# A change to a kernel

A Trainium2 kernel in raw Bass. Each change is traced through the code before it is run; then its result is given, and at the end why.

## The inputs

From the reference program:

~~~python
D_MODEL = 1024
BATCH = 1
SEQ = 512
DEPTH = 1
DEC_BATCH = 1
DEC_SEQ = 1024
PAST_LEN = 128
D_MIX = D_MODEL
A_WIDTH = D_MIX // 2
B_WIDTH = D_MIX - A_WIDTH
CHUNK = 128
A_HEADS = 4
A_HEAD_DIM = A_WIDTH // A_HEADS
POOL_WINDOWS = (2, 4, 8, 16)
B_GROUPS = len(POOL_WINDOWS)
B_GROUP_DIM = B_WIDTH // B_GROUPS
N_GROUPS = 4
EXPERTS_PER_GROUP = 8
N_EXPERTS = N_GROUPS * EXPERTS_PER_GROUP
TOP_K = 2
D_EXPERT = D_MODEL // 2
ROW_BLOCK = 128
N_MOD = 6
LN_EPS = 1e-5
ALPHA = (2.0 * DEPTH) ** 0.25
BETA = (8.0 * DEPTH) ** -0.25
kernel_name = "hybrid_sgu_pool_hmoe_encoder"
_drawn_inputs = setup_inputs
def setup_inputs(seed: int = 0) -> dict:
    key = jax.random.key(seed)
    ks = jax.random.split(key, 26)
    L = DEPTH
    def nrm(k, shape, s):
        return jax.random.normal(k, shape, jnp.float32) * s
    return {
        "x_prompt": nrm(ks[0], (BATCH, SEQ, D_MODEL), 1.0),
        "x_sample": nrm(ks[1], (DEC_BATCH, DEC_SEQ, D_MODEL), 1.0),
        "c_prompt": nrm(ks[2], (BATCH, D_MODEL), 1.0),
        "c_sample": nrm(ks[3], (DEC_BATCH, D_MODEL), 1.0),
        "w_ada": nrm(ks[4], (L, D_MODEL, N_MOD * D_MODEL), D_MODEL ** -0.5),
        "b_ada": nrm(ks[5], (L, N_MOD * D_MODEL), 0.02),
        "w_in": nrm(ks[6], (L, D_MODEL, 2 * A_WIDTH + B_WIDTH), D_MODEL ** -0.5),
        "v_norm_g": 1.0 + nrm(ks[7], (L, A_WIDTH), 0.02),
        "v_norm_b": nrm(ks[8], (L, A_WIDTH), 0.02),
        "w_spatial": nrm(ks[9], (L, A_HEADS, CHUNK, CHUNK), CHUNK ** -0.5),
        "b_spatial": 1.0 + nrm(ks[10], (L, A_HEADS, CHUNK), 0.1),
        "w_pool": nrm(ks[11], (L, B_GROUPS, B_GROUP_DIM, B_GROUP_DIM), B_GROUP_DIM ** -0.5),
        "pool_scale": 1.0 + nrm(ks[12], (L, B_WIDTH), 0.1),
        "w_out": nrm(ks[13], (L, D_MIX, D_MODEL), BETA * D_MIX ** -0.5),
        "ln1_g": 1.0 + nrm(ks[14], (L, D_MODEL), 0.02),
        "ln1_b": nrm(ks[15], (L, D_MODEL), 0.02),
        "w_route_group": nrm(ks[16], (L, D_MODEL, N_GROUPS), D_MODEL ** -0.5),
        "b_route_group": nrm(ks[17], (L, N_GROUPS), 0.01),
        "w_route_expert": nrm(ks[18], (L, D_MODEL, N_EXPERTS), D_MODEL ** -0.5),
        "b_route_expert": nrm(ks[19], (L, N_GROUPS, EXPERTS_PER_GROUP), 0.01),
        "w_gate_up": nrm(ks[20], (L, N_EXPERTS, D_MODEL, 2 * D_EXPERT), D_MODEL ** -0.5),
        "w_down": nrm(ks[21], (L, N_EXPERTS, D_EXPERT, D_MODEL), BETA * D_EXPERT ** -0.5),
        "ln2_g": 1.0 + nrm(ks[22], (L, D_MODEL), 0.02),
        "ln2_b": nrm(ks[23], (L, D_MODEL), 0.02),
    }
def setup_inputs(seed=0):
    import zlib
    import numpy as np
    out = dict(_drawn_inputs(seed))
    spreads = {}
    factors = {'v_norm_g': 5.944,
     'v_norm_b': 8.0,
     'b_route_group': 20.694,
     'b_route_expert': 13.566,
     'ln2_g': 7.961,
     'ln2_b': 8.214,
     'b_spatial': 3.036,
     'pool_scale': 2.76}
    for name, (base, spread) in spreads.items():
        noise = np.random.default_rng([zlib.crc32(name.encode()), seed]).standard_normal(out[name].shape)
        drawn = base * np.exp(spread * noise) if base else spread * noise
        out[name] = __import__('jax').numpy.asarray(drawn.astype(out[name].dtype))
    for name, factor in factors.items():
        out[name] = (out[name] * factor).astype(out[name].dtype)
    return out
~~~

## The kernel

This version passes the check below. Parts that the changes do not touch are left out, as marked.

~~~python
from contextlib import ExitStack
import concourse.bass as bass
from concourse import mybir
F32 = mybir.dt.float32
F32R = mybir.dt.float32r
I32 = mybir.dt.int32
ACT = mybir.ActivationFunctionType
ALU = mybir.AluOpType
AX = mybir.AxisListType
P = 128
D = 1024
KD = D // P
SEQS = (512, 1024)
T = sum(SEQS)
NT = T // P
# ... lines 16 to 19 left out
NG = 4
EPG = 8
NE = NG * EPG
# ... lines 23 to 78 left out
def encoder(nc, ins, outs):
    ctx = ExitStack()
    with ctx:
# ... lines 82 to 90 left out
            def take(self, name, shape, dt=F32):
                n = 4
                for s in shape[1:]:
                    n *= s
                t = nc.alloc_sbuf_tensor_at(name, list(shape), dt, offset=self.at)
                self.at += (n + 31) // 32 * 32
                assert self.at <= top, (name, self.at - top)
                return t
# ... lines 99 to 133 left out
        router_w = r.take("router_w", [P, KD, NG + NE])
        router_b = r.take("router_b", [P, NG + NE])
# ... lines 136 to 138 left out
        logits = r.take("logits", [P, NT, NG + NE])
# ... lines 140 to 145 left out
        ident = r.take("ident", [P, P])
# ... lines 147 to 161 left out
        PB0 = r.at
        pbuf = r.take("pbuf", [P, len(WINDOWS), PW])
        AB0 = r.at
        assert PB0 == C0 + 1312 + 40 * KB
        abuf = r.take("abuf", [P, len(WINDOWS), PW])
        SP0 = r.at
        w_spT = r.take("w_spT", [P, HEADS, P])
        s_off = r.take("s_off", [P, HEADS, P])
        mod_rows = [Region(r.at - 2 * KB + KB * s).take(f"mod_rows{s}", [P, ADA_N // 4]) for s in range(2)]
        w_pool = r.take("w_pool", [P, len(WINDOWS), P])
        c_in = r.take("c_in", [2 * KD, P])
        c_act = r.take("c_act", [2 * KD, P])
        col_rows = r.take("col_rows", [NCOL, P])
        cols = r.take("cols", [P, NCOL])
        mod = r.take("mod", [P, 2, CB])
        gain1 = r.take("gain1", [P, 2, KD])
        v_stat = r.take("v_stat", [P, 6])
        v_mv = r.take("v_mv", [P, 2])
        v_rstd = r.take("v_rstd", [P, 1])
        edge_i = r.take("edge_i", [P, EDGE])
        edge_w = r.take("edge_w", [P, 2, len(WINDOWS), EDGE])
# ... lines 183 to 188 stand in the diff
        z2_h = [r.take(f"z2_h{s}", [P, KD, P], F32R) for s in range(2)]
        z2_l = [r.take(f"z2_l{s}", [P, KD, P], F32R) for s in range(2)]
        g1b = r.take("g1b", [P, D])
        sc2b = r.take("sc2b", [P, D])
        sh2b = Region(PB0).take("sh2b", [P, D])
        ln_g = r.take("ln_g", [P, D])
        ln_b = r.take("ln_b", [P, D])
        w_mid = Region(W0).take("w_mid", [P, KD, 3, AW])
        w_col = Region(W0 + 48 * KB).take("w_col", [P, KD, 3, AW])
        def halves(t):
            return t[:].rearrange("p (a n) -> p a n", a=2)
        g1b, sc2b, sh2b = [[halves(b), w_col[:, 2 * j + 2:2 * j + 4, 1, :]] for j, b in enumerate((g1b, sc2b, sh2b))]
        ln_g2, ln_b2 = halves(ln_g), halves(ln_b)
        gain_tmp, squares1 = w_mid[:, 4:6, 1, :], w_mid[:, 6:8, 1, :]
        xr = Region(XS0).take("xr", [P, D])
        res = [w_col[:, 0:2, 1, :], halves(Region(V0).take("res", [P, D]))]
        h2 = Region(AB0).take("h2", [P, D])
        g2_rows = Region(AB0).take("g2_rows", [2, D])
        h2T = Region(SP0).take("h2T", [P, KD, P])
        r = Region(Z0 + 8 * KB)
        tri = r.take("tri", [P, P])
# ... lines 210 to 217 left out
        both = r.take("both", [P, 2, NE])
        earlier = r.take("earlier", [P, 2, NE])
# ... lines 220 to 222 left out
        g_b = r.take("g_b", [P, 2, NG])
# ... lines 224 to 265 left out
        g_a = r.take("g_a", [P, NT, NG])
# ... lines 267 to 316 left out
        ps = [ctx.enter_context(nc.psum_tensor(f"bank{b}", [P, 512], F32)) for b in range(8)]
        mod_d = nc.dram_tensor("mod_rows", (2, NMOD * D), F32).ap()
        h2_d = nc.dram_tensor("h2_rows", (1 + T, D), F32).ap()
        x1_d = nc.dram_tensor("x1_rows", (T, D), F32).ap()
        y_d = nc.dram_tensor("y_rows", (PAIRS, D), F32).ap()
        x_in = (ins["x_prompt"][0], ins["x_sample"][0])
        y_out = (outs[0][0], outs[1][0])
        def x_rows(q, t):
            return x_in[q][bass.ds((t - SEQ_TILES[q][0]) * P, P), :]
        def bcast(row, n):
            return row.to_broadcast([P, n])
        w_ada = ins["w_ada"][0].rearrange("(k p) n -> p k n", p=P)
        w_in = ins["w_in"][0].rearrange("(k p) n -> p k n", p=P)
        w_out = ins["w_out"][0].rearrange("(k p) n -> p k n", p=P)
        w_gu = ins["w_gate_up"][0].rearrange("e (k p) n -> e p k n", p=P)
        w_dn = ins["w_down"][0].rearrange("e (k p) n -> e p k n", p=P)
        S = {n: sem(n) for n in (
            "c_loaded rows_loaded small_loaded sp_rows_loaded wsp_loaded ident_made c_silu cT_made c_ready mod_init"
            " colsT_made cols_ready wspT_made wspT_ready rowsum_made rowsum_ready off_made off_ready"
            " edge_iota spl_ones"
            " x_loaded xT_made x0_ready x0_used ada_first ada_made mod_row mod_cols mod_made"
            " k_mod k_high k_low win_h_made win_l_made h_ready hT_h_made hT_l_made"
            " late_made late_row rows_added0 rows_added1 g2_loaded g2_made g2_row g2_added"
            " u_made u_gelu v_made v_gelu v_stats v_rs v_normed p_made p_copied p_kept s_made a_ready"
# ... lines 341 to 347 stand in the diff
            " y_idx y_scattered"
            " last_loaded y_half y_summed f_gated f_taken f_stats f_rstd_made f_gained f_ready f_diag f_summed f_copied f_stored"
            " dve_steps pool_steps dve_carrier pool_carrier sp_carrier"
        ).split()}
        ada_loaded = [sem(f"ada_loaded{s}") for s in range(ADA0_SLOTS)]
        win_loaded = [sem(f"win_loaded{s}") for s in range(WIN_SLOTS)]
        wout_loaded = [sem(f"wout_loaded{j}") for j in range(KD // 2)]
        gu_loaded = [sem(f"gu_loaded{c}") for c in range(4)]
        y_loaded = [sem(f"y_loaded{s}") for s in range(F_SLOTS)]
        x1_loaded = [sem(f"x1_loaded{g}") for g in range(2)]
        dn_loaded = [sem(f"dn_loaded{c}") for c in range(2)]
        def gu_slot(buf, e, c):
            n = (4 * e + c) % GU_SLOTS
            return buf[:, n, :, :] if isinstance(n, int) else buf[:, bass.ds(n, 1), :, :].rearrange("p a k n -> p (a k) n")
        def dn_slot(buf, e, c):
            n = (2 * e + c) % DN_SLOTS
            return buf[:, n, :, :] if isinstance(n, int) else buf[:, bass.ds(n, 1), :, :].rearrange("p a k n -> p (a k) n")
        def z_cols(pair, s):
            return z2T[:, Z_AT[pair], :, s * P:(s + 1) * P]
        def late_slot(n):
            return n % 2 if n < N_LATE - 1 else 0
        def late_by(i, where):
# ... lines 370 to 374 left out
        def _(sp):
# ... lines 376 to 435 left out
            for dst, src in ((router_w[:, :, 0:NG], ins["w_route_group"][0].rearrange("(k p) n -> p k n", p=P)),
                             (router_w[:, :, NG:NG + NE], ins["w_route_expert"][0].rearrange("(k p) n -> p k n", p=P)),
                             (router_b[:, 0:NG], bcast(ins["b_route_group"], NG)),
                             (router_b[:, NG:NG + NE], bcast(ins["b_route_expert"].rearrange("a g e -> a (g e)"), NE))):
# ... lines 440 to 526 left out
            def refill(i, first=False):
# ... lines 528 to 532 left out
                if first:
# ... lines 534 to 541 left out
                if not first:
# ... lines 543 to 548 left out
            refill(0, first=True)
# ... lines 550 to 557 left out
                load_x1(t)
            sp.wait_ge(S["gu_used"], 4 * n_blocks)
            sp.wait_ge(S["g2_added"], 16)
            for dst, src in ((g2b[0], mod_d[0:1, 5 * D:6 * D]), (g2b[1], mod_d[1:2, 5 * D:6 * D]),
                             (ln2_g, ins["ln2_g"]), (ln2_b, ins["ln2_b"])):
                sp.dma_start(dst[:], bcast(src, D)).then_inc(S["last_loaded"], 16)
            sp.wait_ge(S["y_scattered"], n_blocks * 16)
            for t in range(NT):
                s = t % F_SLOTS
                if t >= F_SLOTS:
                    sp.wait_ge(S["y_summed"], 2 * (t - F_SLOTS + 1))
                for part in ((slice(0, 512), slice(512, D)) if t == 0 else (slice(0, D),)):
                    sp.dma_start(y0[s][:, part], y_d[bass.ds(t * P, P), part]).then_inc(y_loaded[s] if part.start == 0 else S["y_half"], 16)
                    sp.dma_start(y1[s][:, part], y_d[bass.ds(T + t * P, P), part]).then_inc(y_loaded[s] if part.start == 0 else S["y_half"], 16)
                if 3 <= t < 6:
                    load_x1(2 * t)
                    load_x1(2 * t + 1)
        @block.gpsimd
        def _(pool):
            st = Steps(pool, S["pool_steps"], S["pool_carrier"])
            st.done(pool.memset(ident[:], 0.0))
            st.sync()
# ... lines 580 to 585 stand in the diff
            pool.memset(sp_l[:], 1.0).then_inc(S["spl_ones"], 1)
            def power(t):
                pool.wait_ge(S["v_stats"], t + 1)
                nc.gpsimd.tensor_tensor(v_rstd[:], v_mv[:, 1:2], half_neg[:], ALU.pow).then_inc(S["v_rs"], 1)
            def add_rows(i, where):
                if (i, where) in POINTS:
                    n = POINTS.index((i, where))
                    c = 2 * D + n * ADA_N
                    pool.wait_ge(S["late_row"], n + 1)
                    if n >= 2:
                        pool.wait_ge(S[f"rows_added{n % 2}"], 64 * (n // 2))
                    rows, w = (open_rows if n < N_OPEN else late_rows)[n % 2], ADA_N // 4
                    for j in range(4):
                        nc.gpsimd.dma_start(mod_d[:, c + j * w:c + (j + 1) * w], rows[32 * j:32 * j + 2, :], accum_op=ALU.add).then_inc(S[f"rows_added{n % 2}"], 16)
            def routing_consts():
                pool.wait_ge(S["z2_l_made"], 2)
                pool.memset(ones[:], 1.0).then_inc(S["rt_consts"], 1)
                pool.memset(earlier[:, 0, :], 0.0).then_inc(S["rt_consts"], 1)
                st.done(pool.memset(tri[:], 1.0))
                st.sync()
                nc.gpsimd.affine_select(out=tri[:], in_=tri[:], compare_op=ALU.is_gt, fill=0.0, base=0,
                                        pattern=[[1, P]], channel_multiplier=-1).then_inc(S["rt_consts"], 1)
# ... lines 608 to 634 left out
            def gather(i, first=False):
                if not first:
                    pool.wait_ge(S["gathered"], 16 * i)
                    pool.wait_ge(S["xgT_made"], i)
                nc.gpsimd.tensor_copy(g_idx[:], table_g[:, bass.ds(0 if first else column(i), 1)]).then_inc(S["idx_ready"], 1)
# ... lines 640 to 659 left out
            gather(0, first=True)
# ... lines 661 to 684 left out
        def _(act):
# ... lines 686 to 689 left out
            nc.scalar.activation(c_cols[:], c_ps, ACT.Copy).then_inc(S["c_ready"], 1)
            def copy_x0(b):
                first = 1 if b % 2 == 0 else 0
                nc.scalar.activation(h_raw[0][:, 4 * (b % 2) + first:4 * (b % 2) + 4, b // 2 * P:(b // 2 + 1) * P],
                                     ps[b][:, first * P:].rearrange("p (k m) -> p k m", k=4 - first), ACT.Copy).then_inc(S["x0_ready"], 1)
            def high_h(t):
                half = slice(t % 2 * P, (t % 2 + 1) * P)
                act.wait_ge(S["h_ready"], t - 1)
                nc.scalar.activation(hT_h[t // 2 % 2][:, :, half], h_raw[t // 2 % 2][:, :, half], ACT.Copy).then_inc(S["hT_h_made"], 1)
            def mod_row_out(k):
# ... lines 700 to 702 left out
                nc.scalar.activation(mod_rows[k % 2][0:98, :], ps[6 + k % 2][0:98, 0:ADA_N // 4], ACT.Copy).then_inc(S["mod_row"], 1)
            def high_win(k):
                act.wait_ge(win_loaded[k % WIN_SLOTS], 16 * (k // WIN_SLOTS + 1))
                for part in ((slice(0, AW), slice(AW, 3 * AW)) if k == 0 else (slice(0, 3 * AW),)):
                    nc.scalar.activation(win_h[:, k, part], win_raw[k % WIN_SLOTS][:, part], ACT.Copy).then_inc(S["win_h_made"], 1)
            def k_high(k):
                act.wait_ge(S["k_mod"], k + 1)
                nc.scalar.activation(hT_h[0][:, k, :], h_raw[0][:, k, :], ACT.Copy).then_inc(S["k_high"], 1)
            def open_row(n):
                act.wait_ge(S["ada_made"], KD + n + 1)
                nc.scalar.activation(open_rows[n][0:98, :], ps[6 + n][0:98, 0:ADA_N // 4], ACT.Copy).then_inc(S["late_row"], 1)
            mod_row_out(0)
            act.wait_ge(S["colsT_made"], 1)
            nc.scalar.activation(cols[:], ps[7][:, 0:NCOL], ACT.Copy).then_inc(S["cols_ready"], 1)
# ... lines 717 to 735 left out
            def row_out(i, where):
                if (i, where) in POINTS:
# ... lines 738 to 741 left out
                    nc.scalar.activation(late_rows[n % 2][0:98, :], ps[POINT_BANK[where]][0:98, 0:ADA_N // 4], ACT.Copy).then_inc(S["late_row"], 1)
# ... lines 743 to 750 left out
            def copy_p(i, b):
                act.wait_ge(S["p_made"], 2 * i + b + 1)
                act.wait_ge(S["p_kept"], i)
                nc.scalar.activation(pbuf[:, 2 * b:2 * b + 2, HALO:HALO + PT], ps[2 + b][:].rearrange("p (k m) -> p k m", k=2), ACT.Copy).then_inc(S["p_copied"], 1)
            def high_z(t, s, pair):
                if not (isinstance(t, int) and t < 2):
                    act.wait_ge(S["mix_made"], t - 1)
                nc.scalar.activation(z2_h[s][:], z_cols(pair, s), ACT.Copy).then_inc(S["z2_h_made"], 1)
            def high_wout(b):
                for j in range(KD // 2):
                    act.wait_ge(wout_loaded[j], 16 * (b + 1))
                    nc.scalar.activation(wout_h[:, 2 * j:2 * j + 2, 2 * b, :], wout_raw[:, 2 * j:2 * j + 2, 2 * b, :], ACT.Copy).then_inc(S["wout_h_made"], 1)
# ... lines 763 to 772 left out
            nc.scalar.activation(w_spT[:], ps[4][:].rearrange("p (h q) -> p h q", h=HEADS), ACT.Copy).then_inc(S["wspT_ready"], 1)
            act.wait_ge(S["rowsum_made"], 1)
            nc.scalar.activation(sp_r[0:1, :], ps[5][0:1, :], ACT.Copy, scale=-2.0).then_inc(S["rowsum_ready"], 1)
            for i in range(1, NP):
# ... lines 777 to 781 left out
                if i == 1:
                    act.wait_ge(S["off_made"], 1)
                    nc.scalar.activation(s_off[:], ps[4][:].rearrange("p (h q) -> p h q", h=HEADS), ACT.Copy).then_inc(S["off_ready"], 1)
# ... lines 785 to 791 left out
                    high_z(1, 1, 0)
                copy_p(i, 0)
                row_out(i, "p1")
                if i < NP - 1:
                    high_h(2 * i + 2)
                else:
                    high_wout(0)
                copy_p(i, 1)
                row_out(i, "p3")
                if i < NP - 1:
                    high_h(2 * i + 3)
                gelu_v(2 * i)
                if i == NP - 1:
                    high_wout(1)
                gelu_v(2 * i + 1)
            def square(t):
                act.wait_ge(S["shift_ready"], t + 1)
                nc.scalar.activation(squares1, res[t % 2], ACT.Square, bias=mv[:, 0:1], accum_out=stat[:, 1:2]).then_inc(S["res_normed"], 1)
            def copy_h2T(t):
                act.wait_ge(S["h2T_made"], t + 1)
                if t >= 1:
                    act.wait_ge(S["logit_made"], t)
# ... lines 814 to 819 stand in the diff
                    act.wait_ge(S["b_copied"], NP)
                    act.wait_ge(S["fb_copied"], 2)
                if t == 2:
                    copy_h2T(0)
                if t < NT - 2:
                    high_z(t + 2, t % 2, t // 2 + 1)
# ... lines 826 to 831 stand in the diff
            def high_dn(e, c):
                act.wait_ge(dn_loaded[c], 16 * (e + 1))
                nc.scalar.activation(dn_slot(dn_h, e, c), dn_slot(dn_raw, e, c), ACT.Copy).then_inc(S["dn_split_h"], 1)
            def silu(i):
                act.wait_ge(S["gu_used"], 4 * i + 4)
                if not (isinstance(i, int) and i == 0):
                    act.wait_ge(S["act_ready"], i)
                nc.scalar.activation(act_s[:], ps[0][:], ACT.Silu).then_inc(S["silu_made"], 1)
            def high_aT(i):
                act.wait_ge(S["aT_e_made"], i + 1)
                nc.scalar.activation(aT_h[:], ps[4][:].rearrange("p (k m) -> p k m", k=KE), ACT.Copy).then_inc(S["aT_h_made"], 1)
            def high_xT(i):
                act.wait_ge(S["xgT_made"], i + 1)
                for b in range(2):
                    last = nc.scalar.activation(xT_h[:, 4 * b:4 * b + 4, :], ps[2 + b][:].rearrange("p (k m) -> p k m", k=4), ACT.Copy)
                last.then_inc(S["xT_h_made"], 1)
            act.sem_inc(S["y_ready"], 1)
            def take_y(i):
                act.wait_ge(S["dn_used"], 2 * i + 2)
                act.wait_ge(S["y_scattered"], 16 * i + 16)
                for b in range(2):
                    last = nc.scalar.activation(y_sb[:, 512 * b:512 * (b + 1)], ps[5 + b][:], ACT.Copy)
# ... lines 854 to 867 left out
            for b in range(2):
                nc.scalar.activation(g2_rows[:, b * AW:(b + 1) * AW], ps[b][0:2, :], ACT.Copy).then_inc(S["g2_row"], 1)
# ... lines 870 to 876 left out
            def expert_block(i, first=False):
# ... lines 878 to 881 left out
                if first:
# ... lines 883 to 887 left out
                if first:
# ... lines 889 to 896 left out
            expert_block(0, first=True)
# ... lines 898 to 901 left out
            for t in range(NT):
                for c in range(2):
                    last = nc.scalar.activation(diag[:, c, t, :], ident[:], ACT.Copy, scale=wts[:, c, t:t + 1])
# ... lines 905 to 907 left out
            for b in range(2):
                nc.scalar.activation(last_h[:, 512 * b:512 * (b + 1)], ps[5 + b][:], ACT.Copy, scale=last_w[:, 0:1]).then_inc(S["w_act"], 1)
# ... lines 910 to 912 left out
            def f_copy(t):
                i = PE_TILES.index(t)
                for b in range(2):
                    act.wait_ge(S["f_summed"], 2 * i + b + 1)
                    nc.scalar.activation(fin[t][:, 512 * b:512 * (b + 1)], ps[2 * (t % F_BANKS) + b][:], ACT.Copy).then_inc(S["f_copied"], 1)
                act.wait_ge(S["f_copied"], 2 * i + 2)
                f_store(t)
            for t in range(NT):
                act.wait_ge(S["f_taken"], t + 1)
                nc.scalar.activation(f_mean[:, t:t + 1], f_sum[:, t:t + 1], ACT.Copy, scale=-1.0 / D).then_inc(S["f_stats"], 1)
                act.wait_ge(S["f_stats"], 2 * t + 1)
                nc.scalar.activation(squares[:], fin[t][:], ACT.Square, bias=f_mean[:, t:t + 1], accum_out=f_sqsum[:, t:t + 1]).then_inc(S["f_stats"], 1)
                if t >= 3 and t - 3 not in PE_TILES:
                    act.wait_ge(S["f_ready"], t - 2)
                    f_store(t - 3)
                if t - 1 in PE_TILES:
                    act.wait_ge(S["f_rstd_made"], t)
                    nc.scalar.activation(diag_r[:, PE_TILES.index(t - 1), :], ident[:], ACT.Copy, scale=f_rstd[:, t - 1:t]).then_inc(S["f_diag"], 1)
                if t - 2 in PE_TILES:
                    f_copy(t - 2)
            act.wait_ge(S["f_ready"], NT - 1 - len(PE_TILES))
            f_store(NT - 2)
            for b in range(2):
                act.wait_ge(S["f_ready"], NT - len(PE_TILES) + b)
                f_store(NT - 1, 512 * b, 512 * (b + 1))
            act.wait_ge(S["f_stored"], 16 * (NT + 1))
        @block.vector
        def _(dve):
            st = Steps(dve, S["dve_steps"], S["dve_carrier"])
            nv = nc.vector
# ... lines 943 to 948 stand in the diff
                st.done(nv.tensor_scalar(edge_w[:, 1, g, :], edge_i[:], -1.0, float(EDGE + w // 2), ALU.mult, ALU.add))
            st.sync()
            for g, w in enumerate(WINDOWS):
                st.done(nv.tensor_scalar(edge_w[:, 1, g, :], edge_w[:, 1, g, :], float(w), None, ALU.min))
            st.sync()
            st.done(nv.reciprocal(edge_w[:], edge_w[:]))
            st.sync()
            def high_gain(lo):
                st.done(nv.tensor_scalar(gain1[:, :, lo:lo + 1], mod[:, :, KD + lo:KD + lo + 1], 1.0, None, ALU.add))
                st.sync()
            def low_win(k):
                dve.wait_ge(S["win_h_made"], k + 2)
                part = slice(AW if k == 0 else 0, 3 * AW)
                nv.tensor_tensor(win_l[:, k, part], win_raw[k % WIN_SLOTS][:, part], win_h[:, k, part].bitcast(F32), ALU.subtract).then_inc(S["win_l_made"], 1)
            def low_win_u():
                dve.wait_ge(S["win_h_made"], 1)
                nv.tensor_tensor(win_l[:, 0, 0:AW], win_raw[0][:, 0:AW], win_h[:, 0, 0:AW].bitcast(F32), ALU.subtract).then_inc(S["x0_used"], 1)
            def modulate_k(pair, k, src):
                return nv.tensor_scalar(h_raw[pair][:, k, :], src, gain1[:, 0, k:k + 1], mod[:, 0, k:k + 1], ALU.mult, ALU.add)
            def mods(k):
                dve.wait_ge(S["mod_cols"], k + 1)
# ... lines 970 to 1043 left out
            def pool_p(i):
# ... lines 1045 to 1054 left out
                for e, here, first in ((0, i in FIRST_PAIRS, 0), (1, i in LAST_PAIRS, PT - EDGE)):
                    if here:
                        for g, w in enumerate(WINDOWS):
                            c = slice(first + HALO - w // 2, first + HALO - w // 2 + EDGE)
                            st.done(nv.tensor_tensor(abuf[:, g, c], abuf[:, g, c], edge_w[:, e, g, :], ALU.mult))
                        st.sync()
                        for g, w in enumerate(WINDOWS):
                            c = slice(first + HALO - w // 2, first + HALO - w // 2 + EDGE)
                            st.done(nv.tensor_tensor(abuf[:, g, c], abuf[:, g, c], pbuf[:, g, first + HALO:first + HALO + EDGE], ALU.subtract))
# ... lines 1064 to 1134 left out
                    dve.wait_ge(S["x1_stored"], 16 * (t - 1))
                for b in range(2):
                    st.done(nv.tensor_tensor(res[t % 2][:, b, :], ps[2 * (t % 2) + b][:], g1b[q][:, b, :], ALU.mult))
                st.sync()
                dve.wait_ge(S["xr_loaded"], 16 * (t + 1))
                nv.scalar_tensor_tensor(res[t % 2], halves(xr), ALPHA, res[t % 2], ALU.mult, ALU.add, accum_out=stat[:, 0:1]).then_inc(S["res_ready"], 1)
                dve.wait_ge(S["res_ready"], t + 1)
                nv.tensor_scalar(mv[:, 0:1], stat[:, 0:1], -1.0 / D, None, ALU.mult).then_inc(S["shift_ready"], 1)
            def h2_out(t, q):
                dve.wait_ge(S["res_normed"], t + 1)
                nv.tensor_scalar(mv[:, 1:2], stat[:, 1:2], 1.0 / D, EPS, ALU.mult, ALU.add).then_inc(S["var_ready"], 1)
                dve.wait_ge(S["shift_ready"], t + 1)
                if t >= 1:
                    dve.wait_ge(S["h2_stored"], 16 * t)
                    dve.wait_ge(S["h2T_made"], t)
                st.done(nv.scalar_tensor_tensor(halves(h2), res[t % 2], mv[:, 0:1], sc2b[q], ALU.add, ALU.mult))
                dve.wait_ge(S["rstd_ready"], t + 1)
                st.sync()
                nv.scalar_tensor_tensor(halves(h2), halves(h2), rstd[:, 0:1], sh2b[q], ALU.mult, ALU.add).then_inc(S["h2_ready"], 1)
            def x1_out(t):
                st.done(nv.scalar_tensor_tensor(res[t % 2], res[t % 2], mv[:, 0:1], ln_g2, ALU.add, ALU.mult))
                st.sync()
# ... lines 1157 to 1163 stand in the diff
                st.sync()
                step(nv.tensor_reduce(em[:], tmp, AX.X, ALU.max))
                step(nv.tensor_tensor(dst, tmp, em[:, :, None].to_broadcast([P, 2, n]), how))
            def select(j):
                a, b = 2 * j, 2 * j + 2
                G, E = logits[:, a:b, 0:NG], logits[:, a:b, NG:NG + NE]
                dve.wait_ge(S["logit_read"], b)
                if j >= 1:
                    dve.wait_ge(S["ranked"], j)
                    st.done(nv.tensor_tensor(earlier[:, 0, :], earlier[:, 1, :], both[:, 1, :], ALU.add))
                step(nv.tensor_reduce(gm[:], G, AX.X, ALU.max))
                first_max(g_b[:], g_b[:], gm, G, NG, ALU.not_equal)
                step(nv.scalar_tensor_tensor(e2[:].rearrange("p t (g e) -> p t g e", g=NG), g_b[:, :, :, None].to_broadcast([P, 2, NG, EPG]), -FAR,
                                             E.rearrange("p t (g e) -> p t g e", g=NG), ALU.mult, ALU.add))
                step(nv.tensor_reduce(v12[:, 0, a:b], e2[:], AX.X, ALU.max))
                first_max(oh[:, 0], e_t[:], v12[:, 0, a:b], e2[:], NE)
                step(nv.scalar_tensor_tensor(e2[:], oh[:, 0], -2 * FAR, e2[:], ALU.mult, ALU.add))
                step(nv.tensor_reduce(v12[:, 1, a:b], e2[:], AX.X, ALU.max))
                first_max(oh[:, 1], e_t[:], v12[:, 1, a:b], e2[:], NE)
                nv.tensor_tensor(both[:], oh[:, 0], oh[:, 1], ALU.add).then_inc(S["sel_ready"], 1)
                dve.wait_ge(S["sel_ready"], 2 * j + 1)
                nv.tensor_tensor(earlier[:, 1, :], earlier[:, 0, :], both[:, 0, :], ALU.add).then_inc(S["sel_ready"], 1)
# ... lines 1186 to 1259 left out
            step(nv.tensor_reduce(gmax[:], logits[:, :, 0:NG], AX.X, ALU.max))
            st.done(nv.tensor_tensor(g_a[:], logits[:, :, 0:NG], gmax[:, :, None].to_broadcast([P, NT, NG]), ALU.subtract))
# ... lines 1262 to 1309 left out
            def expert_block(i, first=False, second=False):
# ... lines 1311 to 1322 left out
                if first:
# ... lines 1324 to 1330 left out
            expert_block(0, first=True)
# ... lines 1332 to 1388 left out
        def _(pe):
            mm = nc.tensor.matmul
            def warm(bank, n):
                for _ in range(n):
                    mm(ps[bank][:, 0:P], ident[:], ident[:], start=True, stop=True)
            def three(out, lh, ll, rh, rl, start, stop):
                mm(out, lh, rh, start=start, stop=False)
                mm(out, lh, rl, start=False, stop=False)
                return mm(out, ll, rh, start=False, stop=stop)
            def transposes(t, banks, x):
                for k in range(KD):
                    last = nc.tensor.transpose(ps[banks + k // 4][:, (k % 4) * P:(k % 4 + 1) * P], x[:, k * P:(k + 1) * P], ident[:])
                last.then_inc(S["xT_made"], 1)
            def chunk(bank, j, part, k, s, start, stop):
                out, c = ps[bank + j // 2][:, j % 2 * PT:(j % 2 + 1) * PT], slice(part * AW + j * P, part * AW + (j + 1) * P)
                mm(out, win_h[:, k, c], hT_h[s][:, k, :], start=start, stop=False)
                mm(out, win_h[:, k, c], hT_l[s][:, k, :], start=False, stop=False)
                return mm(out, win_l[:, k, c], hT_h[s][:, k, :], start=False, stop=stop)
# ... lines 1407 to 1409 left out
            def ada0_mm(k):
# ... lines 1411 to 1420 left out
                for kk in range(KD):
                    for j in range(4):
                        last = mm(ps[6 + k % 2][32 * j:32 * j + 2, 0:w], c_cols[:, kk, :], ada0_raw[slot][:, kk, j * w:(j + 1) * w],
                                  start=kk == 0, stop=kk == KD - 1)
                last.then_inc(S["ada_made"], 1)
            def mod_columns(k):
                pe.wait_ge(S["mod_row"], k + 1)
                for a in range(2):
                    pick_rows = ident[0:98, :].rearrange("p (c a m) -> p a c m", c=2, a=2)[:, a, :, 0:2]
                    last = mm(ps[6 + k % 2][64 * a:64 * (a + 1), 0:4], mod_rows[k % 2][0:98, :], pick_rows, start=True, stop=True)
                last.then_inc(S["mod_cols"], 1)
            def next_pair(k, bank):
                if k == 0:
                    pe.wait_ge(S["x_loaded"], 64)
                for a, x in enumerate((xs, xs_b)):
                    last = nc.tensor.transpose(ps[bank][:, PT + a * P:PT + (a + 1) * P], x[:, k * P:(k + 1) * P], ident[:])
                if k >= KD - 2:
                    last.then_inc(S["xT_made"], 1)
            def late_mm(i, where):
                if (i, where) in POINTS:
# ... lines 1441 to 1443 left out
                    for kk in range(KD):
                        for j in range(4):
                            last = mm(ps[POINT_BANK[where]][32 * j:32 * j + 2, 0:w], c_cols[:, kk, :], ada_raw[slot][:, kk, j * w:(j + 1) * w],
                                      start=kk == 0, stop=kk == KD - 1)
                    last.then_inc(S["late_made"], 1)
            def spatial(i):
                pe.wait_ge(S["v_normed"], 2 * i + 2)
                for h in range(HEADS):
                    for a in range(2):
                        c = h % 2 * PT + a * P
                        last = mm(ps[4 + h // 2][:, c:c + P], v_sb[:, a, h * P:(h + 1) * P], w_spT[:, h, :], start=True, stop=True)
                last.then_inc(S["s_made"], 1)
            def spatial_weights(j):
                if j == 0:
                    pe.wait_ge(S["wsp_loaded"], 16)
                    pe.wait_ge(S["v_gelu"], 2)
                    for h in range(HEADS):
                        last = nc.tensor.transpose(ps[4][:, h * P:(h + 1) * P], w_spT[:, h, :], ident[:])
                    last.then_inc(S["wspT_made"], 1)
                elif j == 1:
                    pe.wait_ge(S["wspT_ready"], 1)
                    mm(ps[5][0:1, :], half_neg[:], w_spT[:].rearrange("p h q -> p (h q)"), start=True, stop=True).then_inc(S["rowsum_made"], 1)
                elif j == 2:
                    pe.wait_ge(S["rowsum_ready"], 1)
                    pe.wait_ge(S["sp_rows_loaded"], 32)
                    for h in range(HEADS):
                        last = mm(ps[4][:, h * P:(h + 1) * P], sp_l[:, h * P:(h + 1) * P], sp_r[:, h * P:(h + 1) * P], start=True, stop=True)
# ... lines 1471 to 1473 left out
            def w_pool_mm(i):
                pe.wait_ge(S["pooled"], i + 1)
                lo = pooled_from(i)
                for g, w in enumerate(WINDOWS):
                    c = g % 2 * PT + EDGE
                    last = mm(ps[6 + g // 2][:, c + lo:c + PT - EDGE], w_pool[:, g, :], abuf[:, g, lo + HALO - w // 2:PT - EDGE + HALO - w // 2], start=True, stop=True)
                last.then_inc(S["b_made"], 1)
            def edge_mm(bank):
                for g, w in enumerate(WINDOWS):
                    last = mm(ps[bank][:, g * EDGE:(g + 1) * EDGE], w_pool[:, g, :], abuf[:, g, PT - EDGE + HALO - w // 2:PT + HALO - w // 2], start=True, stop=True)
                last.then_inc(S["fb_made"], 1)
            pe.wait_ge(S["ident_made"], 1)
            pe.wait_ge(S["c_silu"], 1)
            nc.tensor.transpose(ps[4][:, 0:2 * KD], c_act[:], ident[0:2 * KD, 0:2 * KD]).then_inc(S["cT_made"], 1)
# ... lines 1488 to 1494 left out
            nc.tensor.transpose(ps[7][:, 0:NCOL], col_rows[:], ident[0:NCOL, 0:NCOL]).then_inc(S["colsT_made"], 1)
            transposes(1, 2, xs_b)
            mod_columns(0)
            for k in range(KD):
# ... lines 1499 to 1501 left out
                first, end = k == 0, k == KD - 1
                if first:
                    pe.wait_ge(S["x0_ready"], 3)
                for j in range(4):
                    last = chunk(0, j, 0, k, 0, first and j % 2 == 0, end and j % 2 == 1)
# ... lines 1507 to 1516 left out
                if first:
                    pe.wait_ge(S["win_l_made"], 1)
                for half in range(2):
                    last = v_part(half, k, 0, first, end)
                    if end:
                        last.then_inc(S["v_made"], 1)
                if first:
                    pe.wait_ge(S["x0_ready"], 4)
                for j in range(4):
                    last = chunk(2, j, 2, k, 0, first and j % 2 == 0, end and j % 2 == 1)
# ... lines 1527 to 1561 left out
                    last.then_inc(S["p_made"], 1)
                    pe.wait_ge(S["a_ready"], i)
                    late_mm(i, ("p1", "p3")[b])
                    if i < NP - 1:
                        t = 2 * i + 2 + b
                        pe.wait_ge(S["x_loaded"], 16 * (t + 1))
                        if b == 0:
                            pe.wait_ge(S["b_copied"], i)
                        else:
                            pe.wait_ge(S["h_ready"], t - 2)
                        transposes(t, 6, xs)
                for half in range(2):
                    pe.wait_ge(S["late_row"], late_by(i, ("p1", "p3")[half]))
                    for k in range(KD):
                        last = v_part(half, k, s, k == 0, k == KD - 1)
                    last.then_inc(S["v_made"], 1)
            def h2_transposes(t):
                pe.wait_ge(S["h2_ready"], t + 1)
                if not (isinstance(t, int) and t == 0):
                    pe.wait_ge(S["h2T_copied"], t)
                if t >= 3 and t % 2 == 1:
                    pe.wait_ge(S["rank_read"], (t - 1) // 2)
# ... lines 1584 to 1596 stand in the diff
                if b == 1:
                    last.then_inc(S["mix_made"], 1)
            def route(t):
                pe.wait_ge(S["h2T_copied"], t + 1)
# ... lines 1601 to 1608 stand in the diff
                pe.wait_ge(S["sel_ready"], 2 * j + 2)
                mm(out, tri[:], both[:].rearrange("p t e -> p (t e)"), start=True, stop=False)
                mm(out, ones[:], earlier[:].rearrange("p t e -> p (t e)"), start=False, stop=True).then_inc(S["ranked"], 1)
            def pick(j):
                for c in range(2):
                    for t in range(2):
                        pe.wait_ge(S["pick_ready"], 5 * j + 2 * c + t + 2)
                        last = mm(ps[7][:, 0:COLS], pick_in[:, c, t, :], pick_v[:, c, t, :], start=j + c + t == 0, stop=j == 5 and c + t == 2)
                last.then_inc(S["picked"], 1)
            def g2_part(n0, n1):
                pe.wait_ge(S["g2_loaded"], 32)
                pe.wait_ge(S["res_ready"], NT - 1)
                for n in range(n0, n1):
                    b, k = n // KD, n % KD
                    last = mm(ps[b][0:2, :], c_cols[:, k, :], g2_raw[b][:, k, :], start=k == 0, stop=k == KD - 1)
                if n1 == 2 * KD:
                    last.then_inc(S["g2_made"], 1)
            pe.wait_ge(S["u_gelu"], 2 * NP)
            for b in range(2):
                mix_half(0, b, first=True)
            spatial(NP - 1)
            pe.wait_ge(S["b_copied"], NP - 1)
            w_pool_mm(NP - 1)
            mix_half(1, 0)
            pe.wait_ge(S["b_copied"], NP)
# ... lines 1634 to 1644 stand in the diff
                    pick((t - 5) // 2)
                mix_half(t, 1)
                if t == 2:
                    pe.wait_ge(S["fb_copied"], 2)
                    route(0)
                h2_transposes(t - 1)
            g2_part(0, 1)
            rank(4)
            route(NT - 2)
            g2_part(1, 4)
            h2_transposes(NT - 1)
            g2_part(4, 5)
            route(NT - 1)
            pick(4)
            g2_part(5, 8)
            rank(5)
            pe.wait_ge(S["list_dve"], 1)
            mm(ps[5][0:NE, 0:EBLK], total[:], ones[:, 0:EBLK], start=True, stop=True).then_inc(S["list_pe"], 1)
            g2_part(8, 10)
            pick(5)
            pe.wait_ge(S["list_dve"], 2)
            mm(ps[5][0:TAB, 0:NE + 1], nblk_w[:], tri[0:NE, 0:NE + 1], start=True, stop=True).then_inc(S["list_pe"], 1)
            g2_part(10, 13)
            pe.wait_ge(S["list_dve"], 3)
            for v in range(2):
                last = mm(ps[5][0:1, v * TAB:(v + 1) * TAB], e_col[:, v:v + 1], ident[0:TAB, 0:TAB], start=True, stop=True)
            last.then_inc(S["list_pe"], 1)
            g2_part(13, 16)
            def x_transposes(i):
# ... lines 1674 to 1676 left out
                for k in range(KD):
                    last = nc.tensor.transpose(ps[2 + k // 4][:, (k % 4) * P:(k % 4 + 1) * P], xg[:, k * P:(k + 1) * P], ident[:])
# ... lines 1679 to 1694 left out
            def a_transposes_e(i):
# ... lines 1696 to 1698 left out
                for k in range(KE):
                    last = nc.tensor.transpose(ps[4][:, k * P:(k + 1) * P], act_s[:, k * P:(k + 1) * P], ident[:])
# ... lines 1701 to 1713 left out
            def down_last():
# ... lines 1715 to 1718 left out
                for b in range(2):
                    n = slice(512 * b, 512 * (b + 1))
                    for k in range(2):
                        mm(ps[5 + b][:], aT_h[:, k, :], w_h[:, k, n], start=k == 0, stop=False)
                        mm(ps[5 + b][:], aT_h[:, k, :], w_l[:, k, n], start=False, stop=False)
                pe.wait_ge(S["aT_l_made"], last_block + 1)
                for b in range(2):
                    n = slice(512 * b, 512 * (b + 1))
                    for k in range(2):
                        last = mm(ps[5 + b][:], aT_l[:, k, :], w_h[:, k, n], start=False, stop=False)
# ... lines 1729 to 1747 left out
            nc.tensor.transpose(ps[7][:, 0:P], row_sel[:], ident[:]).then_inc(S["list_pe"], 1)
            down(last_block, NE - 1, (1,))
            pe.wait_ge(S["list_dve"], 7)
            mm(ps[7][:, 0:2 * NT], row_selT[:], wts[:].rearrange("p c t -> p (c t)"), start=True, stop=True).then_inc(S["list_pe"], 1)
            pe.wait_ge(S["dn_split_l"], 2 * NE)
            pe.wait_ge(S["w_act"], 2)
            for t in range(NT):
# ... lines 1755 to 1758 left out
                for b in range(2):
# ... lines 1760 to 1762 left out
                    mm(ps[bank + b][:], diag[:, 0, t, :], y0[slot][:, n], start=True, stop=False)
                    mm(ps[bank + b][:], diag[:, 1, t, :], y1[slot][:, n], start=False, stop=False)
                    if t == 0:
                        pe.wait_ge(S["list_dve"], 9 + b)
                    mm(ps[bank + b][:], onehot[:, t, :], last_h[:, n], start=False, stop=False)
                    mm(ps[bank + b][:], onehot[:, t, :], last_l[:, n], start=False, stop=True).then_inc(S["y_summed"], 1)
            for i, t in enumerate(PE_TILES):
                pe.wait_ge(S["f_diag"], i + 1)
                pe.wait_ge(S["f_gained"], t + 1)
                for b in range(2):
                    n, out = slice(512 * b, 512 * (b + 1)), ps[2 * (t % F_BANKS) + b][:]
                    mm(out, ones_row[:], ln2_b[0:1, n], start=True, stop=False)
                    mm(out, diag_r[:, i, :], fin[t][:, n], start=False, stop=True).then_inc(S["f_summed"], 1)
# ... lines 1776 to 1793 left out
~~~

## The check

Each version is built for the chip and then run in the instruction-level simulator with its race detector on. The run must end, and the outputs must be finite and agree with the reference within bounds. A version can fail by a data race, a semaphore race, a deadlock, NaN or inf, wrong values, a read of memory that it has not written, or a refusal by the build. The simulator fills memory that was never written with NaN and refuses most reads of bytes that still belong to an earlier tile. The race detector takes semaphore waits and drains, with what follows from them, as order. Queue order serves between TensorE's matmuls and transposes, except in the row-tile case below; on another engine it does not order a compute instruction's write after an earlier compute instruction's read, whatever the distance. It also counts as data races, when nothing orders them, two engines on one PSUM bank and 32-partition quadrant, reads included; two matmuls from different row tiles of one tiling mode into one bank and quadrant; and two Pool instructions in which different Q7 cores both read or both write the same 16 partitions, the cores being counted from each operand's start partition. A wait on an engine's compute instruction covers its earlier compute instructions. Most reads of SBUF or PSUM bytes last written under another tensor's name are refused, padding included.

## Change 1, to the kernel above

~~~diff
--- before.py
+++ after.py
@@ -183,6 +183,8 @@
         stat = r.take("stat", [P, 2])
         mv = r.take("mv", [P, 2])
         rstd = r.take("rstd", [P, 1])
+        lT = r.take("lT", [P, P])
+        fold = r.take("fold", [P, NG + NE])
         assert C1 == C0 + 1312
         assert r.at <= TOP0
         r = Region(C1)
@@ -341,7 +343,7 @@
             " pooled b_made b_copied fb_made fb_copied"
             " mod2_loaded xr_loaded wout_h_made wout_l_made z2_h_made z2_l_made mix_made res_normed"
             " res_ready var_ready rstd_ready shift_ready x1_ready x1_stored h2_ready h2_stored h2T_made h2T_copied"
-            " logit_made logit_read"
+            " logit_made logit_read fold_made lT_zeroed lT_made lT_copied"
             " rt_consts sel_ready ranked rank_read pick_ready picked tab_ready eid_ready list_pe list_dve w_act"
             " idx_ready gathered xgT_made xT_h_made xT_l_made gu_split_h gu_split_l dn_split_h"
             " dn_split_l gu_used dn_used silu_made act_ready aT_e_made aT_h_made aT_l_made y_ready"
@@ -580,6 +582,7 @@
             nc.gpsimd.affine_select(out=ident[:], in_=ident[:], compare_op=ALU.not_equal, fill=1.0, base=0,
                                     pattern=[[-1, P]], channel_multiplier=1).then_inc(S["ident_made"], 1)
             st.done(pool.memset(half_neg[:], -0.5))
+            pool.memset(lT[:], 0.0).then_inc(S["lT_zeroed"], 1)
             nc.gpsimd.iota(edge_i[:], pattern=[[1, EDGE]], base=0, channel_multiplier=0,
                            allow_small_or_imprecise_dtypes=True).then_inc(S["edge_iota"], 1)
             pool.wait_ge(S["ada_made"], KD + N_OPEN)
@@ -814,6 +817,15 @@
                 for b in range(2):
                     last = nc.scalar.activation(h2T[:, 4 * b:4 * b + 4, :], ps[4 + b][:].rearrange("p (k m) -> p k m", k=4), ACT.Copy)
                 last.then_inc(S["h2T_copied"], 1)
+            def copy_lT(t):
+                act.wait_ge(S["lT_made"], t)
+                if t == 1:
+                    act.wait_ge(S["lT_zeroed"], 1)
+                else:
+                    act.wait_ge(S["logit_made"], t)
+                for g in range(2):
+                    last = nc.scalar.activation(lT[g * P // 2:g * P // 2 + NG + NE, :], ps[6][g * P // 2:g * P // 2 + NG + NE, 0:P], ACT.Copy)
+                last.then_inc(S["lT_copied"], 1)
             for t in range(NT):
                 if t == NT - 4:
                     act.wait_ge(S["a_ready"], NP)
@@ -826,6 +838,8 @@
                 if t >= 2:
                     copy_h2T(t - 1)
                 square(t)
+                if 2 <= t < NT - 1:
+                    copy_lT(t - 1)
             def high_gu(e, c):
                 act.wait_ge(gu_loaded[c], 16 * (e + 1))
                 nc.scalar.activation(gu_slot(gu_h, e, c), gu_slot(gu_raw, e, c), ACT.Copy).then_inc(S["gu_split_h"], 1)
@@ -943,6 +957,8 @@
             def step(ins):
                 st.done(ins)
                 st.sync()
+            dve.wait_ge(S["ident_made"], 1)
+            nv.tensor_tensor(fold[:], ident[:, 0:NG + NE], ident[:, P // 2:P // 2 + NG + NE], ALU.add).then_inc(S["fold_made"], 1)
             dve.wait_ge(S["edge_iota"], 1)
             for g, w in enumerate(WINDOWS):
                 st.done(nv.tensor_scalar(edge_w[:, 0, g, :], edge_i[:], float(w // 2), float(w), ALU.add, ALU.min))
@@ -1157,7 +1173,7 @@
                 nv.scalar_tensor_tensor(res[t % 2], res[t % 2], rstd[:, 0:1], ln_b2, ALU.mult, ALU.add).then_inc(S["x1_ready"], 1)
             def logits_out(t):
                 dve.wait_ge(S["logit_made"], t + 1)
-                nv.tensor_tensor(logits[:, t, :], ps[5 if t == NT - 1 else 6][:, 0:NG + NE], router_b[:], ALU.add).then_inc(S["logit_read"], 1)
+                nv.tensor_tensor(logits[:, t, :], ps[5][:, 0:NG + NE] if t == NT - 1 else ps[6][:, 2 * P:2 * P + NG + NE], router_b[:], ALU.add).then_inc(S["logit_read"], 1)
             def first_max(dst, tmp, mx, src, n, how=ALU.is_equal):
                 for a in range(2):
                     st.done(nv.scalar_tensor_tensor(tmp[:, a, :], src[:, a, :], mx[:, a:a + 1], rev[:, 0:n], ALU.is_ge, ALU.mult))
@@ -1584,13 +1600,15 @@
                 for k in range(KD):
                     last = nc.tensor.transpose(ps[4 + k // 4][:, (k % 4) * P:(k % 4 + 1) * P], h2[:, k * P:(k + 1) * P], ident[:])
                 last.then_inc(S["h2T_made"], 1)
-            def mix_half(t, b, first=False):
+            def mix_half(t, b, first=False, between=None):
                 s = t % 2
                 if b == 0:
                     pe.wait_ge(S["z2_l_made"], t + 1)
                     if t >= 2:
                         pe.wait_ge(S["res_ready"], t - 1)
                 for k in range(KD):
+                    if between is not None and k == KD // 2:
+                        route_parts(between)
                     if first:
                         pe.wait_ge(S["wout_l_made"], KD // 2 * b + k // 2 + 1)
                     last = three(ps[2 * s + b][:], z2_h[s][:, k, :], z2_l[s][:, k, :], wout_h[:, k, 2 * b, :], wout_l[:, k, 2 * b, :], k == 0, k == KD - 1)
@@ -1601,8 +1619,20 @@
                 if 1 <= t < NT - 1:
                     pe.wait_ge(S["logit_read"], t)
                 for k in range(KD):
-                    last = mm(ps[5 if t == NT - 1 else 6][:, 0:NG + NE], h2T[:, k, :], router_w[:, k, :], start=k == 0, stop=k == KD - 1)
+                    last = mm(ps[5][:, 0:NG + NE] if t == NT - 1 else ps[6][:, 2 * P:2 * P + NG + NE], h2T[:, k, :], router_w[:, k, :], start=k == 0, stop=k == KD - 1)
                 last.then_inc(S["logit_made"], 1)
+            def route_parts(t):
+                pe.wait_ge(S["h2T_copied"], t + 1)
+                pe.wait_ge(S["logit_read"], t)
+                for k in range(KD):
+                    g = k % 2 * P // 2
+                    last = mm(ps[6][g:g + NG + NE, 0:P], router_w[:, k, :], h2T[:, k, :], start=k < 2, stop=k >= KD - 2)
+                last.then_inc(S["lT_made"], 1)
+            def route_sum(t):
+                if t == 1:
+                    pe.wait_ge(S["fold_made"], 1)
+                pe.wait_ge(S["lT_copied"], t)
+                mm(ps[6][:, 2 * P:2 * P + NG + NE], lT[0:P // 2 + NG + NE, :], fold[0:P // 2 + NG + NE, :], start=True, stop=True).then_inc(S["logit_made"], 1)
             def rank(j):
                 out = ps[4][:, 0:2 * NE]
                 pe.wait_ge(S["h2T_copied"], min(2 * j + 3, NT))
@@ -1634,11 +1664,11 @@
             edge_mm(6)
             mix_half(1, 1)
             for t in range(2, NT):
-                mix_half(t, 0)
+                mix_half(t, 0, between=t - 2 if t >= 3 else None)
                 if t == 2:
                     h2_transposes(0)
                 else:
-                    route(t - 2)
+                    route_sum(t - 2)
                 if t >= 4 and t % 2 == 0:
                     rank(t // 2 - 2)
                 if t >= 5 and t % 2 == 1:
~~~

### Trace

1. The hunks, in order.
 - Region: `lT` [128,128] and `fold` [128,36] are taken after `rstd`.
 - Semaphores: `fold_made lT_zeroed lT_made lT_copied` are added.
 - Pool: a memset of `lT` to 0.
 - ACT: `copy_lT(t)` copies ps[6] into `lT`, called as `copy_lT(t - 1)` for 2 <= t < NT-1.
 - DVE: `fold` is built from two slices of `ident`. `logits_out` now reads ps[6] columns 256:292.
 - PE: `mix_half` gains `between`. `route` writes columns 256:292. `route_parts` and `route_sum` are new, and the loop uses them in place of `route(t - 2)`.

2. Space. `lT` takes 512 bytes and `fold` takes 144, padded to 160, so growth is 672 bytes. `assert C1 == C0 + 1312` names a mark that the two takes after `rstd` do not feed in any printed line. The bound `r.at <= TOP0` depends on left-out lines. The overlay from `Region(C1)` takes 8+8+4+4+4+4 = 32 KB, which ends before PB0 at C1 + 40 KB. `h2T` covers SP0 to SP0+4 KB, which is `w_spT` and `s_off`. `lT` lies beyond `edge_w`, `stat`, `mv` and `rstd`, and the last three are live in the same phase. No printed overlay reaches it.

3. Arithmetic. With P=128, `k % 2 * P // 2` is 0 or 64. Even k adds router_w[:,k,:].T @ h2T[:,k,:], shape [36,128], into rows 0:36; odd k adds into rows 64:100. `fold[p,j]` is 1 at p=j and at p=64+j for j<36; rows 36:64 are 0. `route_sum` contracts partitions 0:100, giving out[token,j] = lT[j,token] + lT[64+j,token], shape [128,36]. That is the full sum over eight k. Only the summation order changes, an fp32 rounding difference.

4. Could the contraction meet NaN in rows 36:64 of `lT`? ACT writes only 0:36 and 64:100. Pool's `memset(lT[:], 0.0)` covers all 128 rows. `copy_lT(1)` waits `lT_zeroed` >= 1 before its write, and PE waits `lT_copied`, so the memset is ordered before both. Zero rows times zero rows of `fold` give 0.

5. Are the two interleaved accumulation groups safe in one bank? Starts are k=0 (rows 0:36) and k=1 (rows 64:100). By the Trainium skill's PSUM page, a first matmul clears bits for the bank and the quadrants written: 36 rows from 0 touch quadrants 0 and 1, and 36 rows from 64 touch 2 and 3. k=1 therefore leaves the first group alone. Both contract 128 partitions, so there are no different row tiles. Output starts 0 and 64 are legal column tiles. The interruption of `mix_half` between k=3 and k=4 touches bank 6, while its own accumulation is in bank 2*s.

6. Bank 6 between engines, at t=3. PE `route_parts(1)` waits `h2T_copied` 2 and `logit_read` 1, so DVE has read tile 0's logits. ACT `copy_lT(1)` waits `lT_made` 1. PE `route_sum(1)` waits `lT_copied` 1 before it writes columns 256:292. DVE waits `logit_made` 2. At t=4, `route_parts(2)` waits `logit_read` 2. A middle trip, t=7: `route_parts(5)` waits `logit_read` 5, `copy_lT(5)` waits `lT_made` 5, `route_sum(5)` waits `lT_copied` 5. PE, ACT and DVE take turns, each behind a wait. `route(NT - 2)` still waits `logit_read` 10. `route(0)` follows `fb_copied` 2, as before. `pick` uses ps[7], `rank` uses ps[4], and `g2_part` uses ps[0] and ps[1].

7. Counts. NT=12. `between` is t-2 for t=3..11, so `route_parts` runs on 1..9, and `route_sum` likewise. `copy_lT` runs for t=2..10, on 1..9. `logit_made` is 1 after route(0), 2..10 after the sums, then 11 and 12. `lT_made` after tile t is t, and `lT_copied` after tile t is t. Each semaphore has one incrementing engine.

8. Reuse of `lT` and `h2T`. `copy_lT(2)` waits `logit_made` 2, which `route_sum(1)` raises after reading `lT`. `copy_h2T(t)` waits `logit_made` t; that now comes from `route_sum(t-1)`, and the earlier `route_parts(t-1)` on PE is covered by it. ACT's two copies in `copy_lT` are signalled by the second, which covers the first.

9. Could ACT's blocking inside `copy_lT` close a cycle? In iteration t, ACT stops until `route_parts(t-1)` in PE iteration t+1. PE needs `z2_l_made` t+2, `res_ready` t, `h2T_copied` t and `logit_read` t-1. `high_z(t+1)` was issued in ACT iteration t-1, and `copy_h2T(t-1)` comes earlier in iteration t. ACT's next iteration begins with `high_z(t+3)`, which needs `mix_made` t+2, or at the end with `copy_h2T(t)`, which needs `h2T_made` t+1. Both come later on PE than this point, so nothing PE needs lies behind the block. For t=10, `copy_lT(9)` needs `route_parts(9)` in PE iteration 11; `copy_h2T(10)` follows PE's last `h2_transposes(10)` in that iteration.

10. The opposite direction: `route_sum(t-2)` needs `copy_lT(t-2)`, which follows `square(t-1)`, which needs `shift_ready` t and hence DVE's residual for t-1. That residual needs `mix_made` t, given in PE iteration t-1. A DVE order with `logits_out(t-2)` before residual t-1 would close a cycle. The DVE loop is left out. Such an order would have made DVE idle for the next tile's mix, and no printed line shows it. The earlier placement of the `logit_read` wait, halfway through `mix_half(t,0)`, gives up no signal, since `mix_made` is raised only at b == 1.

11. New operands. The Pool memset is in SBUF. ACT reads PSUM and writes fp32 SBUF from partitions 0 and 64, both aligned starts for 36 rows. DVE's `fold` has both inputs starting at partition 0, behind `ident_made`; its one reader waits `fold_made` at t=1 and later sums follow on PE. On Pool, the memset sits after `half_neg`'s and before `iota`, which write different tensors. The DVE `fold` write shares nothing with its neighbours.

12. Weighing. No fault is visible. The riskiest new access is ACT's read of ps[6] beside PE and DVE use of that bank; `pe.wait_ge(S["lT_copied"], t)` and `pe.wait_ge(S["logit_read"], t)` close it. What remains is the unseen `TOP0` bound and the unseen DVE order. The forecast is a pass.

Verdict before the run: it passes the check (chance of passing: 84 in 100).

### Result

The version passed the check. It also gave the right result on a Trainium2 chip.

## Why change 1 passed

A near version failed with a data race:

~~~text
PsumBankConflict: PSUM bank conflict (core 0): DVE READ(bank6) and the earlier PE WRITE(bank6) both use PSUM bank 6, partitions 0-31, and nothing orders them: the earlier instruction is PE instruction #2486 and engine DVE is only synchronized with PE instructions through #2459.
Prior Instruction I-6818 :  PE Matmult out=[dt.float32@bank6_set:[[512, 36], [1, 128]]] in=[dt.float32@h2T_135_set+768:[[1024, 128], [1, 128]], dt.float32@router_w_74_set+216:[[288, 128], [1, 36]]] start_tensor_calc=False stop_tensor_calc=True tile_size=(128, 64) tile_position=(0, 0) 
[cut]
~~~

From that version to this one:

~~~diff
--- before.py
+++ after.py
@@ -1624,6 +1624,5 @@
             def route_parts(t):
                 pe.wait_ge(S["h2T_copied"], t + 1)
-                if t > 1:
-                    pe.wait_ge(S["lT_copied"], t - 1)
+                pe.wait_ge(S["logit_read"], t)
                 for k in range(KD):
                     g = k % 2 * P // 2
@@ -1634,5 +1633,4 @@
                     pe.wait_ge(S["fold_made"], 1)
                 pe.wait_ge(S["lT_copied"], t)
-                pe.wait_ge(S["logit_read"], t)
                 mm(ps[6][:, 2 * P:2 * P + NG + NE], lT[0:P // 2 + NG + NE, :], fold[0:P // 2 + NG + NE, :], start=True, stop=True).then_inc(S["logit_made"], 1)
             def rank(j):
~~~

The tightest place is PSUM bank 6. After change 1, `route_parts(t)` writes `ps[6][g:g + NG + NE, 0:P]` halfway through `mix_half`. DVE's `logits_out` reads the previous tile's sums from `ps[6][:, 2 * P:2 * P + NG + NE]`. The columns are disjoint, but the bank and quadrants are shared, and both the check and the Trainium skill's PSUM page count that as a conflict.

`pe.wait_ge(S["logit_read"], t)`, before the k loop in `route_parts`, closes it: DVE has finished tile t-1 before the first write. For t > 1 that read followed `route_sum(t - 1)`, which waited for `lT_copied`, so the same wait also covers ACT's read of the previous partials; for t = 1 it followed `route(0)`, and there are no earlier partials.

In place of that line the near version had `lT_copied` t-1, and only for t > 1, which says nothing of DVE's read; it kept `logit_read` in `route_sum`, after the writes. Its message fits. The PE write has tile_size (128, 64), position (0, 0), h2T+768 and router_w+216, which is k=6 with g=0. It is #2486, while DVE was ordered only through #2459. The message does not print the tile index.

The remaining turns hold too: `copy_lT` waits for `lT_made`, `route_sum` waits for `lT_copied`, and the two starts clear different quadrants. Pool's memset, ordered by `lT_zeroed`, keeps rows 36:64 finite.

The trace in hindsight. The forecast was right. Step 6 decided it, with step 12: PE, ACT and DVE take turns on bank 6, and `logit_read` stands before the partial writes, the line the near version lacked at that point. Step 5 rightly separated the two accumulation groups by quadrant. Step 2 left the `TOP0` bound and part of the overlay map open, since the lines are left out; the build and run settle both. Step 10 set aside a DVE order that would close a cycle partly by a guess about idling, the DVE loop being left out; the completed run settles that no such cycle exists.

To carry over. When a change adds a second PSUM tenant to a bank, check that its first write waits for every other engine's last read of that bank and quadrant, even at disjoint columns; a wait placed later, before the final matmul, does not cover the earlier writes.
